# A change to a kernel

A Trainium2 kernel in raw Bass. Each change is traced through the code before it is run; then its result is given, and at the end why.

## The inputs

From the reference program:

~~~python
D_MODEL = 2048
BATCH = 1
SEQ = 256
DEPTH = 1
FOX_HEADS = 8
FOX_HEAD_DIM = 128
FOX_WIDTH = FOX_HEADS * FOX_HEAD_DIM
NSA_HEADS = 8
NSA_KV_GROUPS = 2
NSA_HPG = NSA_HEADS // NSA_KV_GROUPS
NSA_QK_DIM = 192
NSA_V_DIM = 128
NSA_WIDTH = NSA_HEADS * NSA_V_DIM
CMP_BLOCK = 32
CMP_STRIDE = 16
CMP_HIDDEN = 256
SEL_BLOCK = 64
SEL_TOPK = 16
SEL_LOCAL = 2
FORCE_SCORE = 1.0e4
WINDOW = 512
Q_BLOCK = 128
SEL_Q_CHUNK = 32
KV_K = NSA_KV_GROUPS * NSA_QK_DIM
KV_V = NSA_KV_GROUPS * NSA_V_DIM
D_FF = -(-(8 * D_MODEL) // (3 * 256)) * 256
RMS_EPS = 1e-6
IN_SPLITS = (FOX_WIDTH, FOX_WIDTH, FOX_WIDTH, FOX_HEADS,
             NSA_HEADS * NSA_QK_DIM, KV_K, KV_V, KV_K, KV_V, KV_K, KV_V,
             3 * NSA_HEADS, D_MODEL, D_MODEL)
D_IN = sum(IN_SPLITS)
DEPTH_2 = 2
N_MIXERS = 2
GRID_W = 64
N_META = 16
NORM_EPS = 1e-6
ATTN_HEADS = 16
ATTN_KV_HEADS = 8
ATTN_GROUP = ATTN_HEADS // ATTN_KV_HEADS
ATTN_HEAD_DIM = 128
ATTN_WIDTH = ATTN_HEADS * ATTN_HEAD_DIM
def setup_inputs(seed=0):
    out = dict(first_inputs(seed))
    for name, value in second_inputs(seed + 1).items():
        if name != "x":
            out[name + "_2"] = value
    return out
def setup_inputs(seed=0):
    import zlib
    import numpy as np
    out = dict(_drawn_inputs(seed))
    spreads = {}
    factors = {'norm_attn': 3.102,
     'fox_q_gain': 8.0,
     'fox_k_gain': 8.0,
     'nsa_q_gain': 8.0,
     'nsa_kc_gain': 8.0,
     'nsa_ks_gain': 8.0,
     'nsa_kw_gain': 8.0,
     'cmp_pe_k': 8.0,
     'cmp_pe_v': 13.917,
     'attn_q_norm_2': 3.354,
     'attn_k_norm_2': 3.546,
     'gla_o_norm_2': 200.0,
     'norm_ffn': 4.415,
     'post_norm_2': 27.699,
     'gla_gk_bias_2': 4.111}
    for name, (base, spread) in spreads.items():
        noise = np.random.default_rng([zlib.crc32(name.encode()), seed]).standard_normal(out[name].shape)
        drawn = base * np.exp(spread * noise) if base else spread * noise
        out[name] = __import__('jax').numpy.asarray(drawn.astype(out[name].dtype))
    for name, factor in factors.items():
        out[name] = (out[name] * factor).astype(out[name].dtype)
    return out
~~~

## The kernel

This version passes the check below. Parts that the changes do not touch are left out, as marked.

~~~python
from contextlib import ExitStack
import numpy as np
import concourse.bass as bass
from concourse import mybir
P = 128
T = 256
META = 16
TM = T + META
D = 2048
KC = D // P
HB = KC // 2
D_FF = 5632
FOX_H, FOX_D = 8, 128
NSA_H, NSA_G, NSA_DK, NSA_DV = 8, 2, 192, 128
NB_C = 15
GQ_KV, GQ_D = 8, 128
GLA_H, GLA_C = 4, 64
EPS = 1e-6
SCRATCH = 2048
BIG = 1e30
# ... lines 21 to 24 left out
AX = mybir.AxisListType.X
# ... lines 26 to 38 left out
V_FQ, V_FK, V_NQ, V_KC, V_KS, V_KW, V_AQ, V_AK, V_ON = 112, 113, 114, 115, 116, 117, 118, 119, 120
N_VA = 124
V_PEK, V_PEV, V_PET, V_TQ = 0, 32, 64, 96
N_VB = 100
K_ID, K_TRI, K_ONE, K_I128, K_I192, K_ID2048, K_DIST, K_DISTC, K_MASKC, K_SLOPE, K_EPS = (
    0, 128, 384, 640, 768, 896, 1024, 1280, 1310, 1340, 1348)
N_K = 1349
# ... lines 46 to 73 left out
class Chain:
    def __init__(self, eng, sem):
        self.eng, self.sem, self.n, self.at = eng, sem, 0, 0
    def begin(self, i, per, base):
        self.at, self.n, self.per = base + per * i, 0, per
    def link(self, ins):
        self.n += 1
        ins.then_inc(self.sem, 1)
        self.eng.wait_ge(self.sem, self.at + self.n)
    def end(self):
        assert self.n == self.per, (self.n, self.per)
def program(nc, a, const, out):
    with ExitStack() as ctx:
# ... lines 87 to 90 left out
        def sem(name):
            return ctx.enter_context(nc.semaphore(name))
# ... lines 93 to 102 left out
        G = sb("g_buf", [P, 2 * KC * TM])
        con = sb("con", [P, N_K])
        VA = sb("vec_a", [P, N_VA])
        VB = sb("vec_b", [P, N_VB])
        RS = sb("rms", [P, TM])
        W = sb("work", [P, 7936])
# ... lines 109 to 111 left out
        ones = con[:, K_ONE:K_ONE + T]
        tri = con[:, K_TRI:K_TRI + T]
        i128, i192, i2048 = (con[:, k:k + P] for k in (K_I128, K_I192, K_ID2048))
        psU = [bank("ps_unit0"), bank("ps_unit1")]
        psS = [bank("ps_score0"), bank("ps_score1")]
        psT = [bank("ps_turn0"), bank("ps_turn1")]
        psN, psO = bank("ps_norm"), bank("ps_out")
# ... lines 119 to 161 left out
        def mm_block(pe, U, h, n, i, xh, xl, k0, dst, N, kb=HB, w=P, start=True, stop=True):
# ... lines 163 to 166 left out
            for k in range(kb):
# ... lines 168 to 171 left out
                mm = pe.matmul(dst, wl, xh[:, k0 + k, 0:N], start=False,
                               stop=stop and k == kb - 1)
            mm.then_inc(block_done, 1)
# ... lines 175 to 180 left out
        def evac(dve, U, n, i, dst, N=T, lo_p=0, hi_p=P, last=True):
            ins = dve.tensor_tensor(dst, psU[U % 2][lo_p:hi_p, 0:N], RS[lo_p:hi_p, 0:N], ALU.mult)
            if last:
                ins.then_inc(evacuated, 1)
# ... lines 185 to 190 left out
        def act_chunk(act, c, kc, v, xh, N):
            apart(act)
            act.activation(ch(xh, kc, N), ch(X, kc, N), ACT.Copy,
                           scale=VA[:, bass.ds(v + kc, 1)]).then_inc(c_hi, 1)
        def act_square(act, c, par, kc, N, wait=True):
# ... lines 196 to 212 left out
        def pe_norm(pe, k, N):
            pe.wait_ge(c_acc, 16 * k + 16)
            pe.matmul(psN[:, 0:N], i2048, ACC[:, 0:N], start=True, stop=True).then_inc(s_nrm, 1)
        def invert_rms(act, pairs, then, n, scale=1.0, whole=None):
            for dst, src in pairs:
                ins = act.activation(dst, src, ACT.Ln, bias=con[:, K_EPS:K_EPS + 1], scale=scale)
            ins.then_inc(then, 1)
# ... lines 220 to 222 left out
        def root_rms(act, dst, src, then, n):
            act.activation(dst, src, ACT.Sqrt, bias=con[:, K_EPS:K_EPS + 1]).then_inc(then, 1)
# ... lines 225 to 230 left out
        def act_norm(act, k, N):
            act.wait_ge(s_nrm, k + 1)
            invert_rms(act, [(RS[:, 0:N], psN[:, 0:N])], s_rs, k)
# ... lines 234 to 237 left out
        xtok = G[:, 0:4096].rearrange("p (t d) -> p t d", t=2)
        mtok = G[0:META, 4096:6144]
# ... lines 240 to 246 stand in the diff
        w2v = G[:, 8384:8640].rearrange("p (h d) -> p h d", h=2)
        qr, kr, vr = W[:, 0:256], W[:, 256:512], W[:, 512:768]
        fsq = W[:, 768:1280].rearrange("p (a n) -> p a n", a=2)
# ... lines 250 to 256 stand in the diff
        fx_sq, fx_ssq, fx_nrm, fx_qk = (sem("fx_" + n) for n in ("sq", "ssq", "nrm", "qk"))
        fx_cm, fx_s, fx_ttr, fx_e, fx_p = (sem("fx_" + n) for n in ("cm", "s", "ttr", "e", "p"))
# ... lines 259 to 261 left out
        def fox_scores(pe, h):
            pe.wait_ge(fx_qk, 2 * h + 2)
            pe.wait_ge(fx_cm, h + 1)
# ... lines 265 to 272 stand in the diff
            pe.transpose(psT[0][:, 0:P], fs[:, T:T + P], ident)
            pe.transpose(psT[0][:, P:T], fs[:, 0:P], ident)
# ... lines 275 to 281 left out
        def fox_ssq(pe, h, first=False):
# ... lines 283 to 285 left out
            pe.matmul(psN[:, :], i128, fsq.rearrange("p a n -> p (a n)"), start=True, stop=True)\
# ... lines 287 to 290 left out
        def fox_softmax(dve, ch, h):
# ... lines 292 to 295 left out
            dve.tensor_tensor_reduce(fs[:, T:T + P], psS[0][:, T:T + P], tri[:, P:T], 1.0, 3 * BIG,
                                     ALU.add, ALU.min, fsm[:, 1:2]).then_inc(fx_ttr, 1)
# ... lines 298 to 309 left out
        def fox_normed(dve, h):
            invert_root(dve, fsq.rearrange("p a n -> p (a n)"), fx_nrm, h)
            for which, (src, dst, v) in enumerate(((qr, fq, V_FQ), (kr, fk, V_FK))):
                dve.scalar_tensor_tensor(out=dst, in0=src, scalar=VA[:, v:v + 1],
# ... lines 314 to 324 left out
        def fox_out_lo(dve, h):
            dve.wait_ge(fx_ohi, h + 1)
# ... lines 327 to 343 stand in the diff
        cpk = G[:, 5120:6080].rearrange("p (j n) -> p j n", j=32)
        cpt = G[0:64, 6080:7040].rearrange("p (j n) -> p j n", j=32)
        cpv = G[:, 7040:8000].rearrange("p (j n) -> p j n", j=32)
        hsl = W[:, 2816:2936].rearrange("p (v h n) -> p v h n", v=2, h=2)
        kcr, kctr = W[:, 2936:2966], W[0:64, 2966:2996]
        kcs, kcts = W[:, 2996:3026], W[0:64, 3026:3056]
        kcrs = W[:, 3056:3086]
# ... lines 351 to 354 left out
        cm_hs, cm_kc, cm_kcr, cm_sq, cm_ms, cm_rs = (
            sem("cm_" + n) for n in ("hs", "kc", "kcr", "sq", "ms", "rs"))
# ... lines 357 to 371 left out
        def cmp_windows(pool, src_ap, pe_col, p, dst):
            for g in range(NSA_G):
                for half in range(2):
# ... lines 375 to 378 left out
                    ins = pool.tensor_tensor(dst[0:p, j0:j0 + 16, g * NB_C:(g + 1) * NB_C], win, pe_b,
                                             ALU.add)
            ins.then_inc(cp_ready, 1)
        def cmp_piece(pe, m):
# ... lines 383 to 387 left out
            for jj in range(4):
                for h in range(2):
                    mm = pe.matmul(cmp_banks[2 * (src == 2) + h][:, 0:30],
# ... lines 391 to 393 left out
            mm.then_inc(cw_used, 1)
        def nsa_turn_v(pe, n, U):
            pe.wait_ge(evacuated, U + 1)
            if n:
                pe.wait_ge(nk_v, n)
            for t in range(2):
# ... lines 400 to 415 stand in the diff
            sem("na_" + n) for n in ("pta", "ptd", "o", "ohi", "olo", "vcur"))
        ch_nq = [sem("dve_nq_a"), sem("dve_nq_b")]
# ... lines 418 to 433 stand in the diff
            for br in range(2):
                pe.transpose(psT[br][:, 0:P], nsp[:, br, T:T + P], ident)
                pe.transpose(psT[br][:, P:T], nsp[:, br, 0:P], ident)
                pe.transpose(psT[br][:, T:T + P], nsp[:, br, P:T], ident)
                mm = pe.transpose(psT[br][0:NB_C, 384:512], ncs[:, br, :], ident)
            mm.then_inc(na_t, 1)
        def nsa_values(pe, n, a_):
            pe.wait_ge(na_pta, n + 1)
            pe.wait_ge(na_ptd, n + 1)
            if a_:
                pe.wait_ge(na_olo, n)
# ... lines 445 to 451 stand in the diff
        def nsa_softmax(dve, ch, n):
            ch.link(dve.tensor_scalar(ntab, con[:, K_DIST:K_DIST + T],
# ... lines 454 to 466 stand in the diff
            dve.tensor_tensor(ncs, ncs, nsm[:, 4:6].unsqueeze(2).broadcast_to([P, 2, NB_C]),
                              ALU.subtract).then_inc(na_ttr, 1)
        def nsa_exp(act, n):
            act.wait_ge(na_ttr, n + 1)
            for br in range(2):
                act.activation(nsp[:, br, 0:T], nsp[:, br, 0:T], ACT.Exp,
                               bias=nsm[:, 2 * br + 1:2 * br + 2], scale=-1.0,
                               accum_out=nsm[:, 6 + 2 * br + 1:6 + 2 * br + 2])
                act.activation(nsp[:, br, T:T + P], nsp[:, br, T:T + P], ACT.Exp,
                               bias=nsm[:, 2 * br:2 * br + 1], scale=-1.0,
                               accum_out=nsm[:, 6 + 2 * br:6 + 2 * br + 1])
            act.activation(ncs, ncs, ACT.Exp, scale=-1.0).then_inc(na_e, 1)
        def nsa_weights(dve, ch, n):
            dve.wait_ge(na_e, n + 1)
            maskc = con[:, K_MASKC:K_MASKC + 30].rearrange("p (t n) -> p t n", t=2)
# ... lines 482 to 494 left out
        def nsa_copy_a(act, n):
            act.wait_ge(na_t, n + 1)
            act.activation(npt[:, 0, :], psT[0][:, 0:384], ACT.Copy)
            act.activation(nptc[:, 0:P], psT[0][0:NB_C, 384:512], ACT.Copy).then_inc(na_pta, 1)
        def nsa_copy_d(dve, n):
            dve.wait_ge(na_t, n + 1)
            dve.tensor_copy(npt[:, 1, :], psT[1][:, 0:384])
            dve.tensor_copy(nptc[:, P:T], psT[1][0:NB_C, 384:512]).then_inc(na_ptd, 1)
# ... lines 503 to 552 left out
        swap, upto, after = (con2[:, 2 * T + P * n:2 * T + P * (n + 1)] for n in range(3))
# ... lines 554 to 561 left out
        avt = W[:, 5700:6084].rearrange("p (t d) -> p t d", t=3)
        apt = G[:, 4352:5984].rearrange("p (k h n) -> p k h n", k=3, h=2)
# ... lines 564 to 572 left out
        def ga_ssq(pe, j, first=False):
# ... lines 574 to 577 left out
            for n, b in enumerate((psT[0], psS[0], psS[1])):
                mm = pe.matmul(b[:, 0:TM], i128, asq[:, n], start=True, stop=True)
            mm.then_inc(aq_ssq, 1)
        def ga_perm(pe, j, first=False):
# ... lines 582 to 584 left out
            for n, b in enumerate((psT[0], psT[1], psN)):
                mm = pe.matmul(b[:, 0:T], swap, axn[:, n, 0:T], start=True, stop=True)
            mm.then_inc(aq_perm, 1)
            for t in range(2):
                pe.transpose(psO[:, t * P:(t + 1) * P], avr[:, t * P:(t + 1) * P], ident)
            pe.transpose(psO[0:META, T:T + P], avr[:, T:TM], ident).then_inc(aq_vt, 1)
        def ga_scores(pe, j):
# ... lines 592 to 596 left out
            pe.matmul(psN[0:2 * META, 0:TM], amq, aqk[:, 0, :], start=True, stop=True)\
              .then_inc(aq_s, 1)
        def ga_turn(pe, j):
            pe.wait_ge(aq_p, j + 1)
            for n in range(5):
                p = P if n < 4 else 2 * META
                for k in range(3):
                    kp = P if k < 2 else META
                    mm = pe.transpose(s_banks[n][0:kp, k * p:(k + 1) * p],
                                      ap_[0:p, n, k * P:k * P + kp], ident[0:p, 0:p])
            mm.then_inc(aq_t, 1)
        def ga_values(pe, j):
            pe.wait_ge(aq_pa, j + 1)
            pe.wait_ge(aq_pd, j + 1)
# ... lines 611 to 619 stand in the diff
            dve.scalar_tensor_tensor(out=axn[:, 0], in0=aw[:, 0], scalar=VA[:, V_AK:V_AK + 1],
                                     in1=asq[:, 0], op0=ALU.mult, op1=ALU.mult)
            dve.scalar_tensor_tensor(out=axn[:, 1:3], in0=aw[:, 1:3], scalar=VA[:, V_AQ:V_AQ + 1],
                                     in1=asq[:, 1:3], op0=ALU.mult, op1=ALU.mult).then_inc(aq_n, 1)
            dve.wait_ge(aq_n, j + 1)
        def ga_rope(dve, c, j):
            dve.wait_ge(aq_perm, j + 1)
            for n, b in enumerate((psT[0], psT[1], psN)):
# ... lines 628 to 630 left out
            c.link(dve.tensor_tensor(aqk[:, :, 0:T], axn[:, :, 0:T],
                                     cos.unsqueeze(1).broadcast_to([P, 3, T]), ALU.mult))
            dve.tensor_tensor(aqk[:, :, 0:T], aqk[:, :, 0:T], arot, ALU.add).then_inc(aq_r, 1)
        def ga_min(dve, j):
            dve.wait_ge(aq_s, j + 1)
            for n in range(5):
                p = P if n < 4 else 2 * META
                ins = dve.tensor_reduce(asm[0:p, n:n + 1], s_banks[n][0:p, 0:TM], AX, ALU.min)
            ins.then_inc(aq_min, 1)
        def ga_exp(act, j):
            act.wait_ge(aq_min, j + 1)
            for n in range(5):
                p = P if n < 4 else 2 * META
                ins = act.activation(ap_[0:p, n], s_banks[n][0:p, 0:TM], ACT.Exp,
                                     bias=asm[0:p, n:n + 1], scale=-1.0,
                                     accum_out=asm[0:p, 5 + n:6 + n])
            ins.then_inc(aq_e, 1)
        def ga_weights(dve, c, j):
# ... lines 649 to 651 left out
            for n in range(5):
                p = P if n < 4 else 2 * META
                ins = dve.tensor_scalar(ap_[0:p, n], ap_[0:p, n], asm[0:p, 10 + n:11 + n], None,
                                        ALU.mult)
            ins.then_inc(aq_p, 1)
# ... lines 657 to 663 left out
        def ga_copy_a(act, j):
            act.wait_ge(aq_t, j + 1)
            for n in range(2):
                ins = ga_copy_pt(act_copy(act), n)
            ins.then_inc(aq_pa, 1)
# ... lines 669 to 677 left out
        def ga_copy_v(act, j):
            act.wait_ge(aq_vt, j + 1)
            act.activation(avt[:, 0:2], psO[:, 0:T].rearrange("p (t d) -> p t d", t=2), ACT.Copy)
            act.activation(avt[0:META, 2], psO[0:META, T:T + P], ACT.Copy).then_inc(aq_v, 1)
# ... lines 682 to 687 left out
        def ga_gated(dve, j):
# ... lines 689 to 691 left out
            for h, b in enumerate((psO, psN)):
                ins = dve.tensor_tensor(apr[:, h], b[:, 0:TM], G[:, bass.ds(2 * TM * j + TM * h, TM)],
                                        ALU.mult)
            ins.then_inc(aq_pr, 1)
        def ga_split(pool, j):
            pool.wait_ge(aq_pr, j + 1)
            apart(pool)
            pool.tensor_copy(AH[:, bass.ds(2 * j, 2), :], apr).then_inc(aq_hi, 1)
            pool.wait_ge(aq_hi, j + 1)
            apart(pool)
            pool.tensor_tensor(AL[:, bass.ds(2 * j, 2), :], apr, AH[:, bass.ds(2 * j, 2), :],
# ... lines 703 to 708 left out
        lA = W[:, 2724:3492].rearrange("p (t n) -> p t n", t=3)
        lBm = W[:, 3492:3748].rearrange("p (t n) -> p t n", t=2)
        lsq = wide(2724, 4, T)
# ... lines 712 to 720 stand in the diff
        lkr = [[(0, (n + 1) * GLA_C) for n in range(GC)], [(n * GLA_C, T) for n in range(GC)]]
        gl_sg, gl_gk, gl_zero, gl_z, gl_zp, gl_l, gl_ex, gl_exp, gl_m = (
# ... lines 723 to 725 left out
        z_banks = [psN, psO, psS[0], psS[1]]
        def gl_load(act, h):
# ... lines 728 to 730 left out
            act.dma_start(lgk[0:16, 0], up[0][:, bass.ds(256 * h, 256)]).then_inc(gl_gk, 16)
            act.dma_start(lgk[16:32, 1], up[1][:, bass.ds(256 * h, 256)]).then_inc(gl_gk, 16)
        def gl_scores(pe, h):
            pe.wait_ge(gl_m, h + 1)
            def pair(dst, s, n, t):
                for c in range(2):
                    mm = pe.matmul(dst, lk[:, s, n, c, t * P:(t + 1) * P],
# ... lines 738 to 745 left out
            for n in range(GC):
                for c in range(2):
                    mm = pe.matmul(psT[1][0:META, n * GLA_C:(n + 1) * GLA_C], lkm[:, n, c, :],
                                   lqd[:, 0, c, n * GLA_C:(n + 1) * GLA_C], start=c == 0, stop=c == 1)
            mm.then_inc(gl_s, 1)
        def gl_mask(dve, c, h):
            dve.wait_ge(gl_s, h + 1)
            for t in range(2):
                own = slice(t * P, (t + 1) * P)
                oth = slice((1 - t) * P, (2 - t) * P)
                dve.tensor_copy(lA[:, t, oth], psS[t][:, oth])
                dve.tensor_tensor(lA[:, t, own], psS[t][:, own], upto, ALU.mult)
                ins = dve.tensor_tensor(lBm[:, t], psS[t][:, T:T + P], after, ALU.mult)
            c.link(ins)
            for t in range(2):
                own = slice(t * P, (t + 1) * P)
                dve.tensor_tensor(lA[:, t, own], lA[:, t, own], lBm[:, t], ALU.add)
            dve.tensor_copy(lA[0:META, 2, :], psT[1][0:META, 0:T]).then_inc(gl_a, 1)
        def gl_out(pe, h):
            pe.wait_ge(gl_a, h + 1)
            pe.wait_ge(gl_v, 4 * h + 4)
            for e in range(4):
                dst = (psO, psN)[e // 2][:, (e % 2) * T:(e % 2 + 1) * T]
# ... lines 769 to 775 stand in the diff
            if m >= 1:
                pe.wait_ge(gl_v, 4 * h + m)
# ... lines 778 to 780 left out
            pe.transpose(b[0:META, T:T + P], lvr[:, m % 2, T:TM], ident).then_inc(gl_vt, 1)
        def gl_copy_v(act, h, m):
# ... lines 783 to 785 left out
            act.activation(lvm[:, m * P:(m + 1) * P], psT[0][0:META, T:T + P], ACT.Copy)\
# ... lines 787 to 792 left out
        def gl_ssqs(pe, h):
            pe.wait_ge(gl_sq, h + 1)
            for e in range(4):
                mm = pe.matmul(psS[0][:, 0:T], i2048, lsq[:, e], start=e == 0, stop=e == 3)
            mm.then_inc(gl_ssq, 1)
# ... lines 798 to 800 left out
        def gl_normed(dve, c, h):
            dve.wait_ge(gl_root, 2 * h + 2)
            for e in range(4):
                src = (psO, psN)[e // 2][:, (e % 2) * T:(e % 2 + 1) * T]
                ins = dve.scalar_tensor_tensor(out=lo_o[:, e], in0=src,
                                               scalar=VA[:, V_ON + e:V_ON + e + 1], in1=lrs,
                                               op0=ALU.mult, op1=ALU.mult)
            c.link(ins)
            gate = G[:, bass.ds(4 * T * h, 4 * T)].rearrange("p (e n) -> p e n", e=4)
            dve.tensor_tensor(lo_o, lo_o, gate, ALU.mult).then_inc(gl_on, 1)
        def gl_out_hi(act, h):
            act.wait_ge(gl_on, h + 1)
            apart(act)
            act.activation(AH[:, bass.ds(4 * h, 4), 0:T], lo_o, ACT.Copy).then_inc(gl_hi, 1)
        def gl_out_lo(dve, h):
            dve.wait_ge(gl_hi, h + 1)
            dve.tensor_tensor(AL[:, bass.ds(4 * h, 4), 0:T], lo_o, AH[:, bass.ds(4 * h, 4), 0:T],
                              ALU.subtract).then_inc(gl_lo, 1)
        def gl_logits(pe, h, first=False):
            pe.wait_ge(gl_gk, 32 * h + 32)
            if not first:
# ... lines 822 to 828 stand in the diff
            dve.wait_ge(gl_zp, h + 1)
            for s in range(2):
                for c in range(2):
                    ins = dve.tensor_scalar(lz[:, 2 * s + c], z_banks[2 * s + c][:, 0:TM],
                                            VA[:, bass.ds(V_GKB + 8 * s + c + 2 * h, 1)], None,
                                            ALU.add)
            ins.then_inc(gl_z, 1)
# ... lines 836 to 844 left out
        def gl_cumulate(dve, c, h):
# ... lines 846 to 852 left out
            for k in range(2):
                ins = dve.tensor_tensor_scan(lcm[:, k, :], ones[:, 0:META], lz[:, k, T:TM], 0.0,
                                             ALU.mult, ALU.add)
            c.link(ins)
        def gl_exponents(dve, c, h):
            for s in range(2):
                for n in range(GC):
# ... lines 860 to 870 left out
                    else:
                        dve.tensor_tensor(dq, ref(GLA_C), q, ALU.subtract)
                        ins = dve.tensor_tensor(dk, k, ref(k1 - k0), ALU.subtract)
            c.link(ins)
            dve.tensor_tensor(lkm, lkm, lcm[:, :, META - 1:META].unsqueeze(1)
                              .broadcast_to([P, GC, 2, META]), ALU.add).then_inc(gl_ex, 1)
# ... lines 877 to 885 left out
        def gl_decayed(dve, h):
# ... lines 887 to 894 left out
            dve.tensor_tensor(lkm, lkm, lqk[:, 2:4, T:TM].unsqueeze(1)
                              .broadcast_to([P, GC, 2, META]), ALU.mult).then_inc(gl_m, 1)
# ... lines 897 to 902 left out
        def y_square(act, U0, c0, i, s, N):
            act.wait_ge(evacuated, U0 + s + 1 + 4 * i)
            act.wait_ge(c_acc, c0 + s + 4 * i - 1)
# ... lines 906 to 914 left out
        def y_add(pool, kc, c0, N, then):
            pool.wait_ge(ys, c0 + kc + 1)
            apart(pool)
            pool.tensor_tensor(ch(X, kc, N), ch(X, kc, N), ch(y, kc, N), ALU.add).then_inc(then, 1)
# ... lines 919 to 1020 left out
        def act_second(act):
# ... lines 1022 to 1076 left out
            act.wait_ge(gl_zero, 1)
# ... lines 1078 to 1113 left out
        def dve_second(dve):
# ... lines 1115 to 1199 left out
            dve.wait_ge(gl_zero, 1)
# ... lines 1201 to 1257 left out
        def pool_second(pool):
            def squares(c0, N):
                for s in range(4):
                    pool_square(pool, c0 + s, s % 2, N, s == 0)
                with pool.Fori(1, 4) as i:
                    for s in range(4):
                        pool_square(pool, c0 + 4 * i + s, s % 2, N)
# ... lines 1265 to 1269 left out
            squares(64, TM)
            pool.wait_ge(s_nrm, 5)
# ... lines 1272 to 1278 stand in the diff
        block = ctx.enter_context(nc.Block())
        @block.sync
        def _(sp):
            sp.dma_start(con[:, :], const[:, 0:N_K]).then_inc(s_con, 16)
# ... lines 1283 to 1288 left out
            for v, name in ((V_FQ, "fox_q_gain"), (V_FK, "fox_k_gain"), (V_NQ, "nsa_q_gain"),
                            (V_KC, "nsa_kc_gain"), (V_KS, "nsa_ks_gain"), (V_KW, "nsa_kw_gain"),
# ... lines 1291 to 1296 left out
            for n, name in enumerate(("nsa_q_gain", "nsa_kc_gain", "nsa_ks_gain", "nsa_kw_gain")):
                sp.dma_start(vb_in[V_TQ + n:V_TQ + n + 1, 0:64], a[name][:, P:NSA_DK]).then_inc(s_vb, 16)
# ... lines 1299 to 1350 left out
        def _(pe):
# ... lines 1352 to 1357 left out
            for kc in range(KC):
# ... lines 1359 to 1363 left out
                pe.transpose(x_banks[kc % 4][:, T:TM], mtok[:, kc * P:(kc + 1) * P],
                             ident[0:META, 0:META]).then_inc(s_xt, 1)
# ... lines 1366 to 1369 left out
            def fox(h):
# ... lines 1371 to 1388 left out
                for t in range(2):
                    mm = pe.transpose(psT[1][:, t * P:(t + 1) * P], vr[:, t * P:(t + 1) * P], ident)
                mm.then_inc(fx_vt, 1)
            pe.wait_ge(evacuated, U_B0 + 2)
            for t in range(2):
                mm = pe.transpose(psT[1][:, 32 * t:32 * t + 24], fz[:, 2, t * P:(t + 1) * P],
                                  ident[0:24, 0:24])
            mm.then_inc(ng_t, 1)
# ... lines 1397 to 1401 left out
            for st in range(3):
                for s in range(5):
# ... lines 1404 to 1411 left out
                    if st and s == 3:
                        pe.wait_ge(nk_sq, st)
                        if st == 1:
                            pe.wait_ge(fx_nrm, 2 * FOX_H)
# ... lines 1416 to 1422 left out
                    if slot >= 4:
                        for _ in range(2):
                            m = next(pieces)
                            if m == 0:
                                pe.wait_ge(fx_olo, FOX_H)
# ... lines 1428 to 1430 left out
            def pair(i):
# ... lines 1432 to 1441 left out
                if first:
# ... lines 1443 to 1449 left out
                    for g_ in range(2):
                        for h in range(2):
                            mm = pe.matmul(psN[0:NB_C, 64 + P * g_:64 + P * (g_ + 1)],
                                           hsl[:, 1, h, g_ * NB_C:(g_ + 1) * NB_C], w2v[:, h],
                                           start=h == 0, stop=h == 1)
                    mm.then_inc(cm_kc, 1)
# ... lines 1456 to 1459 left out
                if first:
                    pe.wait_ge(cm_sq, 1)
                    pe.matmul(psN[:, 320:350], i192, kcs, start=True, stop=False)
                    pe.matmul(psN[:, 320:350], i192[0:64, :], kcts, start=False, stop=True)\
# ... lines 1464 to 1472 left out
                    nsa_values(pe, n + 1, 1)
                pe.wait_ge(nq_sq, 2 * i + 2)
# ... lines 1475 to 1481 stand in the diff
            mm_unit(pe, U_GATE, 4, 0, AH, AL)
            pe.wait_ge(nq_q, 4)
# ... lines 1484 to 1525 left out
            for n in range(8):
                pe.wait_ge(x_final, 2 * n + 2)
                for t in range(2):
# ... lines 1529 to 1531 left out
                    for q in range(2):
                        mm = pe.transpose(x_banks[k % 4][:, q * P:(q + 1) * P],
                                          X[:, 2 * n + q, t * P:(t + 1) * P], ident)
                    mm.then_inc(o_t, 1)
        @block.scalar
        def _(act):
# ... lines 1538 to 1550 left out
            act.activation(fz[0:FOX_H, 1], fz[0:FOX_H, 0], ACT.Abs).then_inc(fx_za, 1)
            act.wait_ge(fx_za, 1)
            act.activation(fz[0:FOX_H, 1], fz[0:FOX_H, 1], ACT.Exp, scale=-1.0).then_inc(fx_za, 1)
            act.wait_ge(fx_za, 2)
            act.activation(fz[0:FOX_H, 1], fz[0:FOX_H, 1], ACT.Ln, bias=1.0).then_inc(fx_za, 1)
# ... lines 1556 to 1599 left out
            def pair(i):
# ... lines 1601 to 1603 left out
                if first:
                    nsa_copy_v(act, 3)
                    act.wait_ge(cw_used, len(CPIECES))
                    for v in range(2):
                        for h in range(2):
                            ins = act.activation(hsl[:, v, h, :], cmp_banks[2 * v + h][:, 0:30], ACT.Silu)
                    ins.then_inc(cm_hs, 1)
# ... lines 1611 to 1613 left out
                if first:
                    act.wait_ge(cm_kcr, 1)
                    act.activation(kcs, kcr, ACT.Square)
                    act.activation(kcts, kctr, ACT.Square).then_inc(cm_sq, 1)
                    act.wait_ge(evacuated, U_NQ + 2)
                    act.activation(nsq, qmr.rearrange("p a n -> p (a n)"), ACT.Square).then_inc(nq_sq, 1)
                else:
                    nsa_copy_a(act, n)
                    act.wait_ge(evacuated, U_NQ + 4 * i + 2)
                    act.activation(nsq, qmr.rearrange("p a n -> p (a n)"), ACT.Square).then_inc(nq_sq, 1)
# ... lines 1624 to 1632 left out
                act.activation(qt_sq, qtr.rearrange("p a n -> p (a n)"), ACT.Square).then_inc(nq_sq, 1)
# ... lines 1634 to 1636 left out
                act.wait_ge(nq_ssq, i + 1)
# ... lines 1638 to 1690 left out
                            act_chunk(act, 32 + s + 4 * i, 4 * i + s, V_PRE, BH, TM)
                            act_square(act, 32 + s + 4 * i, s % 2, 4 * i + s, TM)
            act_second(act)
# ... lines 1694 to 1700 stand in the diff
            st.link(dve.tensor_copy(VB[:, :], psT[0][:, P:P + N_VB]))
            for v, d in ((V_FQ, FOX_D), (V_NQ, NSA_DK), (V_AQ, GQ_D)):
                dve.tensor_scalar(VA[:, v:v + 1], VA[:, v:v + 1], -float(d) ** -0.5, None, ALU.mult)
            dve.tensor_scalar(VB[:, V_TQ:V_TQ + 1], VB[:, V_TQ:V_TQ + 1], -float(NSA_DK) ** -0.5,
# ... lines 1705 to 1717 left out
            evac(dve, U_B0, 0, 0, fz[0:FOX_H, 2], hi_p=FOX_H)
            dve.wait_ge(evacuated, U_B0 + 1)
            dve.wait_ge(s_fb, 16)
            z, zl, zm = fz[0:FOX_H, 0], fz[0:FOX_H, 1], fz[0:FOX_H, 2]
            dve.tensor_scalar(z, zm, fbias[:, 0:1], None, ALU.add).then_inc(fx_z, 1)
            dve.wait_ge(fx_z, 1)
# ... lines 1724 to 1731 stand in the diff
            dve.tensor_copy(gtok[:, :, :], psT[1][:, 0:64].rearrange("p (t n) -> p t n", t=2)[:, :, 0:24])\
               .then_inc(ng_c, 1)
            cf = Chain(dve, ch_fox)
            def fox(h):
                first = isinstance(h, int)
                u = [U_FOX + s for s in range(4)]
                cf.begin(h, 1, -1)
# ... lines 1739 to 1767 left out
            for k, b in enumerate((1, 2, 0)):
                ins = dve.tensor_copy(gtr[:, :, 2 * k:2 * k + 2], gt[:, b])
# ... lines 1770 to 1772 left out
            for slot in range(15):
# ... lines 1774 to 1778 left out
                if slot == 0:
                    dve.wait_ge(fx_qk, 2 * FOX_H)
                    dve.wait_ge(fx_vt, FOX_H)
# ... lines 1782 to 1798 left out
                if slot in (8, 13):
                    km, kt = ((ksm, kst), (kwm, kwt))[k - 1]
# ... lines 1801 to 1817 left out
            def pair(i):
# ... lines 1819 to 1821 left out
                ca.begin(i, 8, -8)
                cb.begin(i, 8, -8)
# ... lines 1824 to 1829 left out
                evac(dve, u[0], 4, i, qmr[:, 0])
# ... lines 1831 to 1834 left out
                split_lo(dve, u[2], 4, i)
                done(dve, u[1], 4, i)
# ... lines 1837 to 1842 stand in the diff
                       .then_inc(cm_kcr, 1)
                else:
# ... lines 1845 to 1849 left out
                done(dve, u[2], 4, i)
                evac(dve, u[2], 4, i, qtr[:, 0], hi_p=64, last=False)
# ... lines 1852 to 1861 stand in the diff
                split_lo(dve, u[3] + 1, 4, i)
                done(dve, u[3], 4, i)
                evac(dve, u[3], 4, i, G[:, bass.ds(8 * T + T * i, T)])
# ... lines 1865 to 1872 left out
            ca.begin(4, 8, -8)
            cb.begin(4, 8, -8)
# ... lines 1875 to 1897 left out
            with dve.Fori(0, 4) as i:
                for s in range(4):
# ... lines 1900 to 1906 left out
                    dve.tensor_tensor(up_m, up_t[:, 0], up_t[:, 1], ALU.add).then_inc(up_mr, 1)
# ... lines 1908 to 1952 left out
            for n in range(8):
                for t in range(2):
                    k = 2 * n + t
                    dve.wait_ge(o_t, k + 1)
                    dve.tensor_copy(otok[:, t, 2 * n * P:2 * (n + 1) * P], x_banks[k % 4][:, 0:T])\
# ... lines 1958 to 1963 stand in the diff
            for m in range(3):
                cmp_load(pool, m)
# ... lines 1966 to 1975 left out
            def group(i, g):
                if not isinstance(i, int) or i > 1:
                    pool.wait_ge(na_olo, 2 * i - 2)
                for dst, src in ((vs_c, vs_t), (vw_c, vw_t)):
# ... lines 1980 to 1985 stand in the diff
            def squares(c0, N, first):
                for s in range(4):
                    pool_square(pool, c0 + s, s % 2, N, first and s == 0)
# ... lines 1989 to 1994 stand in the diff
            pool_second(pool)
_INS = ["x", "norm_attn", "w_in", "fox_f_bias", "fox_q_gain", "fox_k_gain", "nsa_q_gain",
# ... lines 1997 to 2015 left out
~~~

## The check

Each version is built for the chip and then run in the instruction-level simulator with its race detector on. The run must end, and the outputs must be finite and agree with the reference within bounds. A version can fail by a data race, a semaphore race, a deadlock, NaN or inf, wrong values, a read of memory that it has not written, or a refusal by the build. The simulator fills memory that was never written with NaN and refuses most reads of bytes that still belong to an earlier tile. The race detector takes semaphore waits and drains, with what follows from them, as order. Queue order serves between TensorE's matmuls and transposes, except in the row-tile case below; on another engine it does not order a compute instruction's write after an earlier compute instruction's read, whatever the distance. It also counts as data races, when nothing orders them, two engines on one PSUM bank and 32-partition quadrant, reads included; two matmuls from different row tiles of one tiling mode into one bank and quadrant; and two Pool instructions in which different Q7 cores both read or both write the same 16 partitions, the cores being counted from each operand's start partition. A wait on an engine's compute instruction covers its earlier compute instructions. Most reads of SBUF or PSUM bytes last written under another tensor's name are refused, padding included.

## Change 1, to the kernel above

~~~diff
--- before.py
+++ after.py
@@ -240,7 +240,7 @@
         va_in, vb_in = G[:, 6144:6272], G[:, 6272:6400]
         x_banks = [psS[0], psS[1], psT[1], psO]
         fbias = sb("f_bias", [FOX_H, 1])
-        c_row = W[0:FOX_H, 3600:4112].rearrange("p (a n) -> p a n", a=2)
+        c_row = W[0:FOX_H, 3600:3856]
         gtok = sb("nsa_gates_tok", [P, 2, 24])
         gtr = sb("nsa_gates", [P, NSA_H, 6])
         w2k = G[:, 8000:8384].rearrange("p (h d) -> p h d", h=2)
@@ -250,7 +250,7 @@
         fq, fk = W[:, 1280:1536], W[:, 1536:1792]
         fv = W[:, 1792:2048].rearrange("p (t d) -> p t d", t=2)
         fs, fpt = W[:, 2048:2432], W[:, 2432:2816]
-        fcm = W[0:FOX_H, 3072:3584].rearrange("p (a n) -> p a n", a=2)
+        fcm = W[:, 3072:3328]
         fsm = W[:, 3584:3592]
         fz = W[0:24, 4112:4880].rearrange("p (a n) -> p a n", a=3)
         fx_z, fx_za, x_final = sem("fx_logit"), sem("fx_logsig"), sem("x_final")
@@ -265,8 +265,7 @@
             for q0, cols, nk in ((P, slice(0, T), T), (0, slice(T, T + P), P)):
                 dst = psS[0][:, cols]
                 pe.matmul(dst, fq[:, q0:q0 + P], fk[:, 0:nk], start=True, stop=False)
-                pe.matmul(dst, ones[0:FOX_H, 0:P], fcm[:, 0, 0:nk], start=False, stop=False)
-                mm = pe.matmul(dst, fcm[:, 1, q0:q0 + P], ones[0:FOX_H, 0:nk], start=False, stop=True)
+                mm = pe.matmul(dst, ones[:, 0:P], fcm[:, 0:nk], start=False, stop=True)
             mm.then_inc(fx_s, 1)
         def fox_turn(pe, h):
             pe.wait_ge(fx_p, h + 1)
@@ -327,17 +326,16 @@
             dve.tensor_tensor(BL[:, h, 0:T], psO[:, 0:T], BH[:, h, 0:T], ALU.subtract)\
                .then_inc(fx_olo, 1)
         def fox_decay(dve, h):
-            for s in range(2):
-                ins = dve.tensor_scalar(fcm[:, s, :], c_row[:, s, :], con[0:FOX_H, bass.ds(K_ID + h, 1)], None,
-                                        ALU.mult)
-            ins.then_inc(fx_cm, 1)
+            dve.tensor_scalar(fcm[0:FOX_H, :], c_row, con[0:FOX_H, bass.ds(K_ID + h, 1)], None,
+                              ALU.mult).then_inc(fx_cm, 1)
         def area(lo_c, n, p=P, a=2):
             return W[0:p, lo_c:lo_c + n].rearrange("p (a n) -> p a n", a=a)
-        ksm, kwm, kst, kwt = area(3600, 512), area(4112, 512), area(4624, 512, 64), area(5136, 512, 64)
-        vs_t = W[:, 5648:6160].rearrange("p (g t d) -> p g t d", g=2, t=2)
-        vw_t = W[:, 6160:6672].rearrange("p (g t d) -> p g t d", g=2, t=2)
-        kcm, kct = W[:, 6672:6702], W[0:64, 6702:6732]
-        vc_t = W[0:NB_C, 6732:6988].rearrange("p (g d) -> p g d", g=2)
+        kcs_m, kwm, kcs_t, kw_t = area(3600, 544), area(4144, 512), area(4656, 544), area(5200, 512)
+        kcm, kct = kcs_m[:, :, 0:NB_C], kcs_t[0:64, :, 0:NB_C]
+        ksm, kst, kwt = kcs_m[:, :, 16:16 + T], kcs_t[0:64, :, 16:16 + T], kw_t[0:64]
+        vs_t = W[:, 5712:6224].rearrange("p (g t d) -> p g t d", g=2, t=2)
+        vw_t = W[:, 6224:6736].rearrange("p (g t d) -> p g t d", g=2, t=2)
+        vc_t = W[0:NB_C, 6736:6992].rearrange("p (g d) -> p g d", g=2)
         kraw, ktraw, vraw = area(0, 512), area(512, 512, 64), area(1280, 512)
         ksq, ktsq = W[:, 1792:2304], W[0:64, 2304:2816]
         w1s = G[:, 2048:5120].rearrange("p (s j n) -> p s j n", s=3, j=4)
@@ -400,16 +398,19 @@
                 mm = pe.transpose(psT[1][:, t * P:(t + 1) * P], vraw[:, n % 2, t * P:(t + 1) * P], ident)
             mm.then_inc(nk_vt, 1)
         qt_sq = W[0:64, 1536:2048]
-        qmr, qtr, qm, qt = area(0, 512), area(512, 512, 64), area(1024, 512), area(1536, 512, 64)
+        qmr, qtr, qm, qt_all = area(0, 512), area(512, 512, 64), area(1024, 512), area(1536, 512)
+        qt = qt_all[0:64]
         nsq = W[:, 2048:2560]
         nsm = W[:, 2560:2592]
         ncs = W[:, 2592:2622].rearrange("p (t n) -> p t n", t=2)
         ntab, nsp = G[:, 4096:4352], G[:, 4352:5120].rearrange("p (b n) -> p b n", b=2)
         npt = G[:, 5120:5888].rearrange("p (b n) -> p b n", b=2)
-        nptc = G[0:NB_C, 5888:6144]
+        nptc_all = G[:, 5888:6144]
+        nptc = nptc_all[0:NB_C]
         vs_c = G[:, 6144:6400].rearrange("p (t d) -> p t d", t=2)
         vw_c = G[:, 6400:6656].rearrange("p (t d) -> p t d", t=2)
-        vc_c = G[0:NB_C, 6656:6784]
+        vc_all = G[:, 6656:6784]
+        vc_c = vc_all[0:NB_C]
         nq_sq, nq_ssq, nq_nrm, nq_q = (sem("nq_" + n) for n in ("sq", "ssq", "nrm", "q"))
         na_s, na_ttr, na_e, na_p, na_t = (sem("na_" + n) for n in ("s", "ttr", "e", "p", "t"))
         na_pta, na_ptd, na_o, na_ohi, na_olo, na_vc = (
@@ -418,16 +419,11 @@
         def nsa_scores(pe, n, g, a_):
             if a_:
                 pe.wait_ge(na_ttr, n)
-            for br, (km, kt) in enumerate(((ksm, kst), (kwm, kwt))):
-                for q0, cols, nk in ((P, slice(0, T), T), (0, slice(T, T + P), P)):
-                    dst = psS[br][:, cols]
+            for br, c, km, kt in ((0, 16, kcs_m, kcs_t), (1, 0, kwm, kw_t)):
+                for q0, c0, nk in ((P, P + c, T + c), (0, 0, P + c)):
+                    dst = psS[br][:, c0:c0 + nk]
                     pe.matmul(dst, qm[:, a_, q0:q0 + P], km[:, g, 0:nk], start=True, stop=False)
-                    mm = pe.matmul(dst, qt[:, a_, q0:q0 + P], kt[:, g, 0:nk], start=False, stop=True)
-            kcg, kctg = (k.rearrange("p (g n) -> p g n", g=2) for k in (kcm, kct))
-            for t in range(2):
-                dst = psS[0][:, 384 + 16 * t:384 + 16 * t + NB_C]
-                pe.matmul(dst, qm[:, a_, t * P:(t + 1) * P], kcg[:, g, :], start=True, stop=False)
-                mm = pe.matmul(dst, qt[:, a_, t * P:(t + 1) * P], kctg[:, g, :], start=False, stop=True)
+                    mm = pe.matmul(dst, qt_all[:, a_, q0:q0 + P], kt[:, g, 0:nk], start=False, stop=True)
             mm.then_inc(na_s, 1)
         def nsa_turn(pe, n):
             pe.wait_ge(na_p, n + 1)
@@ -445,7 +441,7 @@
             o = psO[:, 0:T]
             pe.matmul(o, vs_c[:, 0, :], npt[:, 0, 0:T], start=True, stop=False)
             pe.matmul(o, vw_c[:, 0, :], npt[:, 1, 0:T], start=False, stop=False)
-            pe.matmul(o, vc_c[:, :], nptc, start=False, stop=False)
+            pe.matmul(o, vc_all, nptc_all, start=False, stop=False)
             pe.matmul(psO[:, P:T], vs_c[:, 1, :], npt[:, 0, T:T + P], start=False, stop=False)
             pe.matmul(psO[:, P:T], vw_c[:, 1, :], npt[:, 1, T:T + P], start=False, stop=True)\
               .then_inc(na_o, 1)
@@ -454,13 +450,14 @@
                                       con[:, bass.ds(K_SLOPE + n, 1)], None, ALU.mult))
             dve.wait_ge(na_s, n + 1)
             apart(dve)
-            for br in range(2):
-                dve.tensor_tensor_reduce(nsp[:, br, 0:T], psS[br][:, 0:T], ntab, 1.0, 3 * BIG,
+            for br, c in ((0, 16), (1, 0)):
+                lo_q, hi_q = psS[br][:, c:c + P], psS[br][:, P + 2 * c:P + 2 * c + T]
+                dve.tensor_tensor_reduce(nsp[:, br, 0:T], hi_q, ntab, 1.0, 3 * BIG,
                                          ALU.add, ALU.min, nsm[:, 2 * br + 1:2 * br + 2])
-                dve.tensor_tensor_reduce(nsp[:, br, T:T + P], psS[br][:, T:T + P], ntab[:, P:T], 1.0,
+                dve.tensor_tensor_reduce(nsp[:, br, T:T + P], lo_q, ntab[:, P:T], 1.0,
                                          3 * BIG, ALU.add, ALU.min, nsm[:, 2 * br:2 * br + 1])
             distc = con[:, K_DISTC:K_DISTC + 30].rearrange("p (t n) -> p t n", t=2)
-            psc = psS[0][:, 384:416].rearrange("p (t n) -> p t n", t=2)[:, :, 0:NB_C]
+            psc = psS[0][:, 0:2 * (P + 16)].rearrange("p (t n) -> p t n", t=2)[:, :, 0:NB_C]
             ch.link(dve.scalar_tensor_tensor(out=ncs, in0=distc, scalar=con[:, bass.ds(K_SLOPE + n, 1)],
                                              in1=psc, op0=ALU.mult, op1=ALU.add))
             ch.link(dve.tensor_reduce(nsm[:, 4:6], ncs, AX, ALU.min))
@@ -611,9 +608,7 @@
             pe.wait_ge(aq_v, j + 1)
             for h, b in enumerate((psO, psN)):
                 for k in range(3):
-                    kp = P if k < 2 else META
-                    mm = pe.matmul(b[:, 0:TM], avt[0:kp, k], apt[0:kp, k, h, :], start=k == 0,
-                                   stop=k == 2)
+                    mm = pe.matmul(b[:, 0:TM], avt[:, k], apt[:, k, h, :], start=k == 0, stop=k == 2)
             mm.then_inc(aq_o, 1)
         def ga_normed(dve, c, j):
             dve.wait_ge(aq_root, 2 * j + 2)
@@ -712,9 +707,12 @@
         lo_o = wide(3812, 4, T)
         lqd = W[:, 3812:4836].rearrange("p (s c n) -> p s c n", s=2, c=2)
         lvt = W[:, 4900:5924].rearrange("p (t d) -> p t d", t=2)
-        lvm = W[0:META, 5924:6436]
-        lr = W[0:32, 6436:6708]
-        lgk = W[0:32, 7120:7632].rearrange("p (s d) -> p s d", s=2)
+        lvm_all = W[:, 5924:6436]
+        lvm = lvm_all[0:META]
+        lr_all = W[:, 6436:6708]
+        lr = lr_all[0:32]
+        lgk_all = W[:, 7120:7632].rearrange("p (s d) -> p s d", s=2)
+        lgk = lgk_all[0:32]
         lrs = W[:, 7632:7888]
         lk = G[:, 4352:8448].rearrange("p (s n c t) -> p s n c t", s=2, n=GC, c=2)
         lkm = G[:, 8448:8576].rearrange("p (n c t) -> p n c t", n=GC, c=2)
@@ -769,7 +767,7 @@
                 es = slice(e * P, (e + 1) * P)
                 pe.matmul(dst, lvt[:, 0, es], lA[:, 0, :], start=True, stop=False)
                 pe.matmul(dst, lvt[:, 1, es], lA[:, 1, :], start=False, stop=False)
-                mm = pe.matmul(dst, lvm[:, es], lA[0:META, 2, :], start=False, stop=True)
+                mm = pe.matmul(dst, lvm_all[:, es], lA[:, 2, :], start=False, stop=True)
             mm.then_inc(gl_o, 1)
         def gl_turn(pe, h, m):
             pe.wait_ge(evacuated, U_GL + m + 1 + 8 * h)
@@ -822,7 +820,7 @@
                 pe.wait_ge(gl_on, h)
             for s in range(2):
                 for c in range(2):
-                    mm = pe.matmul(z_banks[2 * s + c][:, 0:TM], lgk[:, s, c * P:(c + 1) * P], lr,
+                    mm = pe.matmul(z_banks[2 * s + c][:, 0:TM], lgk_all[:, s, c * P:(c + 1) * P], lr_all,
                                    start=True, stop=True)
             mm.then_inc(gl_zp, 1)
         def gl_bias(dve, h):
@@ -1272,7 +1270,8 @@
             for dst in (lk[:, 0, 0, :, GLA_C:P], lk[:, 0, 2, :, 3 * GLA_C:T], lk[:, 1, 1, :, 0:GLA_C],
                         lk[:, 1, 3, :, P:3 * GLA_C], lcum[:, :, :, 0:1]):
                 pool.memset(dst, 0.0)
-            pool.memset(lgk, 0.0).then_inc(gl_zero, 1)
+            pool.memset(lvm_all, 0.0)
+            pool.memset(lgk_all, 0.0).then_inc(gl_zero, 1)
             squares(80, T)
             with pool.Fori(0, KC) as kc:
                 y_add(pool, kc, KC, T, x_final)
@@ -1475,7 +1474,8 @@
                 if not first:
                     pe.wait_ge(nq_nrm, 2 * i)
                 pe.matmul(psN[:, :], i192, nsq, start=True, stop=False)
-                pe.matmul(psN[:, :], i192[0:64, :], qt_sq, start=False, stop=True).then_inc(nq_ssq, 1)
+                pe.matmul(psN[:, :], i192, qt_all.rearrange("p a n -> p (a n)"), start=False, stop=True)\
+                  .then_inc(nq_ssq, 1)
             pair(0)
             with pe.Fori(1, 4) as i:
                 pair(i)
@@ -1694,7 +1694,7 @@
         @block.vector
         def _(dve):
             st = Chain(dve, ch_start)
-            st.begin(0, 6, 0)
+            st.begin(0, 5, 0)
             dve.memset(vb_in, 0.0).then_inc(s_vbz, 1)
             dve.wait_ge(s_vt, 1)
             dve.tensor_copy(VA[:, :], psT[0][:, 0:N_VA])
@@ -1724,8 +1724,7 @@
             dve.wait_ge(fx_za, 3)
             st.link(dve.tensor_scalar(zm, z, 0.0, None, ALU.min))
             st.link(dve.tensor_tensor(zm, zm, zl, ALU.subtract))
-            st.link(dve.tensor_tensor_scan(c_row[:, 0, :], ones[0:FOX_H, :], zm, 0.0, ALU.mult, ALU.add))
-            st.link(dve.tensor_scalar(c_row[:, 1, :], c_row[:, 0, :], -1.0, None, ALU.mult))
+            st.link(dve.tensor_tensor_scan(c_row, ones[0:FOX_H, :], zm, 0.0, ALU.mult, ALU.add))
             done(dve, U_B0 + 1, 0, 0)
             evac(dve, U_B0 + 1, 0, 0, fz[:, 2, :], hi_p=24)
             dve.wait_ge(ng_t, 1)
@@ -1837,6 +1836,8 @@
                 evac(dve, u[1], 4, i, qmr[:, 1])
                 if first:
                     dve.wait_ge(cm_kc, 1)
+                    dve.memset(nptc_all, 0.0)
+                    dve.memset(qt_all[64:P], 0.0)
                     dve.tensor_copy(kcr, psN[:, 0:30])
                     dve.tensor_copy(kctr, psN[0:64, 32:62])
                     dve.tensor_copy(vc_t, psN[0:NB_C, 64:320].rearrange("p (g d) -> p g d", g=2))\
@@ -1852,10 +1853,12 @@
                 evac(dve, u[2], 4, i, qtr[:, 1], lo_p=64)
                 if first:
                     invert_root(dve, kcrs, cm_rs, 0)
-                    dve.scalar_tensor_tensor(out=kcm, in0=kcr, scalar=VA[:, V_KC:V_KC + 1], in1=kcrs,
-                                             op0=ALU.mult, op1=ALU.mult)
-                    dve.scalar_tensor_tensor(out=kct, in0=kctr, scalar=VB[0:64, V_TQ + 1:V_TQ + 2],
-                                             in1=kcrs[0:64, :], op0=ALU.mult, op1=ALU.mult)
+                    by_g = lambda x: x.rearrange("p (g n) -> p g n", g=2)
+                    dve.scalar_tensor_tensor(out=kcm, in0=by_g(kcr), scalar=VA[:, V_KC:V_KC + 1],
+                                             in1=by_g(kcrs), op0=ALU.mult, op1=ALU.mult)
+                    dve.scalar_tensor_tensor(out=kct, in0=by_g(kctr),
+                                             scalar=VB[0:64, V_TQ + 1:V_TQ + 2],
+                                             in1=by_g(kcrs[0:64, :]), op0=ALU.mult, op1=ALU.mult)
                 else:
                     nsa_out_lo(dve, n)
                     nsa_copy_d(dve, n + 1)
@@ -1958,6 +1961,10 @@
                        .then_inc(o_c, 1)
         @block.gpsimd
         def _(pool):
+            pool.memset(fcm, 0.0)
+            pool.memset(kcs_m, 0.0)
+            pool.memset(kcs_t, 0.0)
+            pool.memset(kw_t, 0.0)
             for kc in range(KC):
                 pool_square(pool, kc, kc % 2, T, kc == 0)
             pool.wait_ge(c_x, KC)
@@ -1980,6 +1987,7 @@
                     pool.tensor_copy(dst, src[:, bass.ds(g, 1)].rearrange("p a t d -> p (a t) d"))
                 pool.tensor_copy(vc_c, vc_t[:, bass.ds(g, 1)].rearrange("p a d -> p (a d)"))\
                     .then_inc(na_vc, 1)
+            pool.memset(vc_all, 0.0)
             group(1, 0)
             with pool.Fori(2, 5) as i:
                 group(i, (i - 1) // 2)
@@ -1989,6 +1997,8 @@
             squares(16, T, True)
             with pool.Fori(1, 4) as i:
                 squares(16 + 4 * i, T, False)
+            pool.memset(avt[:, 2], 0.0)
+            pool.memset(apt[:, 2], 0.0)
             squares(32, TM, True)
             with pool.Fori(1, 4) as i:
                 squares(32 + 4 * i, TM, False)
~~~

### Trace

1. Hunks in order.
- `c_row` shrinks to W[0:8, 3600:3856].
- `fcm` becomes W[:, 3072:3328], all partitions.
- `fox_scores` replaces two K=8 matmuls with one K=128 matmul.
- `fox_decay` writes one plane.
- `kcs_m`, `kwm`, `kcs_t`, `kw_t` take W 3600:5712. vs_t, vw_t and vc_t move up to 6992.
- `qt_all`, `nptc_all`, `vc_all` are full-partition views.
- `nsa_scores`, `nsa_softmax` and `nsa_values` change column layout and contraction height.
- `ga_values` drops `kp`. `lvm_all`, `lr_all`, `lgk_all` enter `gl_out` and `gl_logits`.
- Pool gains nine memsets: four at its start, `vc_all`, avt[:,2], apt[:,2], `lvm_all`, and `lgk_all` widened from `lgk`. DVE gains two memsets.
- `nq_ssq` reads full height. `st.begin` goes from 6 to 5, and one linked instruction is removed. kcm and kct are written as [.,2,15].

2. Fox scores. Does dropping the query term change values? The old sum added `fcm[:, 1, q]`, a constant along each row. The row minimum in `fsm` is reduced with `ALU.min` from the same data, as `nsa_softmax` does, and a softmax ignores a row constant. The remaining term is the sum over 128 partitions of fcm, which is c_row[h,k] if rows 8 to 127 are zero. `pool.memset(fcm, 0.0)` gives that, and only rows 0:8 are rewritten. Is `ones` one on all 128 rows? `gl_cumulate` scans `ones[:, 0:META]` with full-partition `lcm` and a multiply, so yes. Values hold.

3. Is the Pool memset ordered before DVE's fcm, c_row and fz writes? Pool issues it before all its `pool_square` work. `pe_norm` waits on `c_acc` at 16, `act_norm` waits `s_nrm`, and evac reads `RS`. The Pool squares therefore come between, and a wait on a Pool instruction covers earlier ones. The increment inside `pool_square` is left out, but `y_square` and `pe_norm` use c_acc as the accumulation count. The order holds on what is printed.

4. Chain count: begin drops 6 to 5, and the removed link is `st.link(dve.tensor_scalar(c_row[:, 1, :] ...`. One less on each side agrees with `end()`.

5. Overlaps of the zeroed tiles. c_row dirties kcs_m rows 0:8, columns 0 to 255 of plane 0. fz[:,0], at 4112:4368, dirties kcs_m rows 0:8, columns 240 to 271 of plane 1. fz[:,2], at 4624:4880, dirties kcs_t rows 0:24. Does leftover data enter a sum? kcs_m has 272 columns per group: 0:15 is kcm, 15 is padding, 16:272 is ksm. Every used column is overwritten on all 128 rows. Column 15 makes one unread output column. In kcs_t the same holds for rows 0:64, and rows 64:128 keep zero since fz reaches only row 23. The dirty bytes are finite and unread in the result.

6. NSA columns. Branch 0, c=16: the first group has q0=128, columns 144:416, nk=272; the second has columns 0:144, nk=144. Softmax reads lo 16:144 and hi 160:416, since 128+32=160. `psc` takes 0:288 as two blocks of 144, giving 0:15 and 144:159. Branch 1: scores go to 128:384 and 0:128; lo is 0:128, hi 128:384. All lie within 512 fp32. The second `start=True` clears bits in the bank but not data, and the first group is already complete, as the Trainium skill's PSUM page states.

7. qt_all rows 64:128. `dve.memset(qt_all[64:P], 0.0)` touches W 1536:2048, formerly vraw (1280:1792) and ksq (1792:2304). Could PE still read vraw? It runs after `dve.wait_ge(cm_kc, 1)`. ACT does `nsa_copy_v(act, 3)` before the `hsl` writes, and PE needs those for cm_kc, so the last vraw transpose is done. ksq's matmul on PE comes earlier in the unit loop. Later writers, qt_sq and qt, use rows 0:64. ACT's square waits on a later evac, so PE's full-height `nq_ssq` read sees zeros. Closed for every pair.

8. nptc_all and vc_all. The nptc_all memset follows cm_kc, after PE's last read of cpk and cpt at G 5888:6144. Copies later fill rows 0:15. The vc_all memset at G 6656:6784 stands after the `group` definition, over cpt bytes. `group(1, 0)` has no na_olo wait, yet it copies vs_t and vc_t, so any wait for them stands above the definition, in lines left out. Given such a wait on vc_t, `cm_kcr` follows cm_kc and the PE reads are over. Both Pool writes start at partition 0, so core k handles the same partitions. PE sees both through na_vc.

9. GA operands. avt[:,2] is W 5956:6084 and apt[:,2] is G 5440:5984, zeroed after squares 16 to 31. Earlier users include vs_t, read by Pool itself with PE, DVE and ACT waits between, and npt and nptc, read by PE before `na_o`. Those squares come after the NSA output. ACT's and DVE's fills of rows 0:16 come after the TM norm, so they follow the memset. Does the code between squares(16) and squares(32) use these bytes? Lines left out decide; nothing printed writes them.

10. GLA logits. lgk_all is zeroed before gl_zero, then DMA fills rows 0:16 and 16:32, ACT having waited gl_zero. lr_all rows 32:128, at W 6436:6708, need finite bytes: con2 at 6200:7096 covers them with constants on 128 rows. Zero times finite is zero.

11. GLA out. lvm_all is zeroed, and rows 0:16 are rewritten by `gl_copy_v`. lA[:, 2] is W 3236:3492; rows 16:128 are not written by `gl_mask`. For h ≥ 1 they have been written, by lsq (2724:3748) among others. For h = 0, fcm covers 3236:3328; the printed lines do not settle what covers 3328:3492. If never written, `gl_out` would read unwritten memory, which the check refuses. The printed lines show no such hole for certain.

12. ksm is now strided. Its writer, after `km, kt = ((ksm, kst), (kwm, kwt))[k - 1]`, is left out; a flattening view there would be refused. The neighbouring kcm writes were regrouped with `by_g`. Nothing printed flattens ksm.

13. Forecast: no certain fault is found. The riskiest new read is lA[:, 2] at h = 0, with avt and apt second. The zeroed stationary operands close the values, and the gl_zero and c_acc waits close the order. A pass is likelier than not; NaN from unwritten rows is the leading alternative.

Verdict before the run: it passes the check (chance of passing: 72 in 100).

### Result

The version failed with a data race.

~~~text
RaceCondition: Single-core race (core 0)
WRITE(g_buf) without proper synchronization with prior op WRITE(g_buf) which is Pool instruction #62, but this WRITE is only synchronized with Pool instructions through #40.
Prior Instruction I-15149 :  PL Memset wait:S[cm_kcr]>=1 out=[dt.float32@g_buf_set+6656:[[8704, 128], [1, 128]]] mode=Const constant=0 
Current Instruction I-15152 :  PL TensorCopy out=[dt.float32@g_buf_set+6656:[[8704, 15], [1, 128]]] in=[dt.float32@work_set+6736:[[7936, 15], [1, 128]]]  update:S[na_vcur]++1
~~~

## Trying a fix

The message pairs two Pool writes of g_buf. The prior one, #62, is `pool.memset(vc_all, 0.0)`: 128 partitions, 128 columns from 6656, held by cm_kcr >= 1. The current one is the copy into `vc_c`: 15 partitions of the same columns, read from work at 6736, raising na_vcur, the semaphore behind `na_vc`. `group(1, 0)` skips its `na_olo` wait, so nothing between the two waits for #62, and the copy knows Pool work only through #40. Step 8 saw that the same cores serve both writes, but queue order on Pool is not accepted as completion. The added memset set it off. A repair can let Pool wait for that memset. A wait at the memset covers every copy; moving it earlier would meet the `cpt` bytes. The other printed added memsets have no such direct Pool rewrite.

~~~diff
--- before.py
+++ after.py
@@ -417,4 +417,5 @@
             sem("na_" + n) for n in ("pta", "ptd", "o", "ohi", "olo", "vcur"))
         ch_nq = [sem("dve_nq_a"), sem("dve_nq_b")]
+        na_vz = sem("na_vzero")
         def nsa_scores(pe, n, g, a_):
             if a_:
@@ -1988,5 +1989,6 @@
                 pool.tensor_copy(vc_c, vc_t[:, bass.ds(g, 1)].rearrange("p a d -> p (a d)"))\
                     .then_inc(na_vc, 1)
-            pool.memset(vc_all, 0.0)
+            pool.memset(vc_all, 0.0).then_inc(na_vz, 1)
+            pool.wait_ge(na_vz, 1)
             group(1, 0)
             with pool.Fori(2, 5) as i:
~~~

The memset now signals its own semaphore, and Pool waits for it before `group(1, 0)`, so each `vc_c` copy follows a finished write. The count is one increment and one wait, outside any loop, and `na_vc` counts stay unchanged. One more semaphore must fit, which is likely. Hidden faults remain possible: the avt and apt memsets may meet left-out feed-forward uses, and `lA[:, 2]` may hold unwritten rows at h = 0. A pass is likelier. Chance of passing: 70 in 100.

The patched version passed the check.

The run confirms the missing order: with the memset's increment and Pool's wait, the race is gone and no later fault showed. It was not run on a chip. The patch makes the order that the message found missing and keeps all that the change set out to do. The first copies to `vs_c` and `vw_c` also wait, although only the `vc_c` copy needs it.

## Why change 1 failed

The check's rule on order decides the case: queue order serves between TensorE's matmuls and transposes, except in the row-tile case, while two Pool writes to the same bytes need a semaphore wait or a drain. Before the change no zeroing write stood ahead of the first `vc_c` copy, and the `na_olo` wait in `group` stood ahead of the later ones.

Harm on a chip is unclear. Both operands start at partition 0, so core 0 makes both writes to partitions 0:15, and the stale data that the Trainium skill's GPSIMD page describes arises between different cores.

The trace in hindsight. Step 8 went wrong. It reached the exact pair and closed it with "Both Pool writes start at partition 0, so core k handles the same partitions." That answers the hazard between different cores. It was taken without a check as ordering two writes to the same bytes.

Step 8's remark that PE sees both writes through `na_vc` orders a reader and not the two writers. Its guess that a wait stood above was right: the message shows one on the memset, but that wait precedes both writes.

Step 1 miscounts: Pool gains eight new memsets and one widened memset, not nine.

Step 11's possible read of unwritten rows of `lA[:, 2, :]` did not occur in the simulator: the patched version keeps that read. Step 13 carried the error of step 8 into the forecast: it took the order as closed and named NaN as the leading alternative, where the fault was a race.

To carry over. When a write is added ahead of another write to the same bytes on one engine other than TensorE, look for a drain between the two, or for a semaphore wait from which the end of the first write follows; on Pool, matching partitions on the same core give no order in this check. A semaphore that only the second write raises, and that a later reader waits for, does not order the two writes.
